# A change to a kernel

A Trainium2 kernel in Tile. Each change is traced through the code before it is run; then its result is given, and at the end why.

## The reference

~~~python
import math
import jax, jax.numpy as jnp
from jax import lax
import numpy as np
D_MODEL = 2048
BATCH = 1
SEQ = 256
DEPTH = 1
N_MEM = 256
D_MIX = D_MODEL
D_CONV = 3 * D_MIX // 8
D_POOL = 3 * D_MIX // 8
D_XATT = D_MIX // 4
CONV_HEAD_DIM = 128
CONV_HEADS = D_CONV // CONV_HEAD_DIM
CONV_WIDTH = 3
POOL_WINDOWS = (2, 4, 8, 16)
POOL_GROUPS = len(POOL_WINDOWS)
POOL_GROUP_DIM = D_POOL // POOL_GROUPS
XATT_HEADS = 4
XATT_HEAD_DIM = D_XATT // XATT_HEADS
D_FF = ((8 * D_MODEL // 3 + 255) // 256) * 256
FFN_CONV_WIDTH = 3
D_IN = 3 * D_CONV + D_POOL + D_XATT
EPS = 1e-6
kernel_name = "hybrid_conv_pool_memxattn_block"
def rmsnorm(x, g):
    xf = x.astype(jnp.float32)
    y = xf * lax.rsqrt(jnp.mean(xf * xf, axis=-1, keepdims=True) + EPS)
    return (y * g.astype(jnp.float32)).astype(x.dtype)
def causal_dwconv(u, w):
    k = w.shape[0]
    s = u.shape[1]
    up = jnp.pad(u, ((0, 0), (k - 1, 0), (0, 0)))
    out = w[k - 1] * u
    for j in range(k - 1):
        out = out + w[j] * up[:, j:j + s]
    return out
def causal_pool_minus_self(v):
    s = v.shape[1]
    vf = v.astype(jnp.float32)
    c = jnp.pad(jnp.cumsum(vf, axis=1), ((0, 0), (1, 0), (0, 0), (0, 0)))
    t = jnp.arange(s, dtype=jnp.float32)[None, :, None]
    outs = []
    for g, k in enumerate(POOL_WINDOWS):
        cg = c[:, :, g]
        hi = cg[:, 1:]
        lo = jnp.pad(cg[:, :s + 1 - k], ((0, 0), (k - 1, 0), (0, 0)))
        cnt = jnp.minimum(t + 1.0, float(k))
        outs.append((hi - lo) / cnt - vf[:, :, g])
    return jnp.stack(outs, axis=2).astype(v.dtype)
def setup_inputs(seed: int = 0) -> dict:
    key = jax.random.key(seed)
    ks = jax.random.split(key, 18)
    f32 = jnp.float32
    nrm = lambda k, shape, scale: (jax.random.normal(k, shape, f32) * scale)
    gain = lambda k, shape: 1.0 + 0.05 * jax.random.normal(k, shape, f32)
    L = DEPTH
    return {
        "x": jax.random.normal(ks[0], (BATCH, SEQ, D_MODEL), f32),
        "mem": jax.random.normal(ks[1], (BATCH, N_MEM, D_MODEL), f32),
        "g_mix": gain(ks[2], (L, D_MODEL)),
        "g_mem": gain(ks[3], (L, D_MODEL)),
        "w_in": nrm(ks[4], (L, D_MODEL, D_IN), D_MODEL ** -0.5),
        "conv_w": nrm(ks[5], (L, CONV_WIDTH, D_CONV), CONV_WIDTH ** -0.5),
        "pool_w": nrm(ks[6], (L, POOL_GROUPS, POOL_GROUP_DIM, POOL_GROUP_DIM), POOL_GROUP_DIM ** -0.5),
        "pool_scale": gain(ks[7], (L, D_POOL)),
        "w_kv": nrm(ks[8], (L, D_MODEL, 2 * D_XATT), D_MODEL ** -0.5),
        "w_out": nrm(ks[9], (L, D_MIX, D_MODEL), D_MIX ** -0.5),
        "g_ffn": gain(ks[10], (L, D_MODEL)),
        "w_up": nrm(ks[11], (L, D_MODEL, 2 * D_FF), D_MODEL ** -0.5),
        "ffn_conv_w": nrm(ks[12], (L, FFN_CONV_WIDTH, 2 * D_FF), FFN_CONV_WIDTH ** -0.5),
        "ffn_conv_b": nrm(ks[13], (L, 2 * D_FF), 0.01),
        "w_down": nrm(ks[14], (L, D_FF, D_MODEL), D_FF ** -0.5),
        "g_final": gain(ks[15], (D_MODEL,)),
    }
def reference(x, mem, g_mix, g_mem, w_in, conv_w, pool_w, pool_scale, w_kv, w_out,
              g_ffn, w_up, ffn_conv_w, ffn_conv_b, w_down, g_final):
    b, s, _ = x.shape
    split_pts = [D_CONV, 2 * D_CONV, 3 * D_CONV, 3 * D_CONV + D_POOL]
    att_scale = 1.0 / math.sqrt(XATT_HEAD_DIM)
    for l in range(DEPTH):
        h = rmsnorm(x, g_mix[l])
        z = h @ w_in[l]
        cb, cc, cx, pv, q = jnp.split(z, split_pts, axis=-1)
        conv_out = cb * causal_dwconv(cc * cx, conv_w[l])
        pooled = causal_pool_minus_self(pv.reshape(b, s, POOL_GROUPS, POOL_GROUP_DIM))
        pool_out = jnp.einsum('bsgc,gcd->bsgd', pooled, pool_w[l]).reshape(b, s, D_POOL)
        pool_out = pool_out * pool_scale[l]
        m = rmsnorm(mem, g_mem[l])
        kv = m @ w_kv[l]
        k, v = jnp.split(kv, 2, axis=-1)
        k = k.reshape(b, N_MEM, XATT_HEADS, XATT_HEAD_DIM)
        v = v.reshape(b, N_MEM, XATT_HEADS, XATT_HEAD_DIM)
        qh = q.reshape(b, s, XATT_HEADS, XATT_HEAD_DIM)
        scores = jnp.einsum('bshd,bmhd->bhsm', qh, k).astype(jnp.float32) * att_scale
        probs = jax.nn.softmax(scores, axis=-1).astype(x.dtype)
        att = jnp.einsum('bhsm,bmhd->bshd', probs, v).reshape(b, s, D_XATT)
        mix = jnp.concatenate([conv_out, pool_out, att], axis=-1)
        x = x + mix @ w_out[l]
        h = rmsnorm(x, g_ffn[l])
        u = causal_dwconv(h @ w_up[l], ffn_conv_w[l]) + ffn_conv_b[l]
        gate, val = jnp.split(u, 2, axis=-1)
        x = x + (jax.nn.silu(gate) * val) @ w_down[l]
    return rmsnorm(x, g_final)
_drawn_inputs = setup_inputs
def setup_inputs(seed=0):
    import zlib
    import numpy as np
    out = dict(_drawn_inputs(seed))
    spreads = {}
    factors = {'g_mem': 8.0, 'ffn_conv_b': 22.53, 'pool_scale': 7.343, 'g_ffn': 4.476}
    for name, (base, spread) in spreads.items():
        noise = np.random.default_rng([zlib.crc32(name.encode()), seed]).standard_normal(out[name].shape)
        drawn = base * np.exp(spread * noise) if base else spread * noise
        out[name] = __import__('jax').numpy.asarray(drawn.astype(out[name].dtype))
    for name, factor in factors.items():
        out[name] = (out[name] * factor).astype(out[name].dtype)
    return out
~~~

## The kernel

This version passes the check below.

~~~python
import math
from contextlib import ExitStack
import concourse.bass as bass
import concourse.tile as tile
from concourse import mybir
from concourse._compat import with_exitstack
from concourse.masks import make_identity
F32 = mybir.dt.float32
F32R = mybir.dt.float32r
AF = mybir.ActivationFunctionType
ALU = mybir.AluOpType
AX = mybir.AxisListType
P = 128
EPS = 1e-6
WINDOWS = (2, 4, 8, 16)
@with_exitstack
def kernel_body(
    ctx: ExitStack,
    tc: tile.TileContext,
    x, mem, g_mix, g_mem, w_in, conv_w, pool_w, pool_scale, w_kv, w_out,
    g_ffn, w_up, ffn_conv_w, ffn_conv_b, w_down, g_final,
    out,
):
    nc = tc.nc
    S, D = x.shape[1], x.shape[2]
    KC = D // P
    TB = S // P
    NCONV = conv_w.shape[2] // P
    NPOOL = pool_scale.shape[1] // P
    NX = w_kv.shape[2] // 2 // P
    DFF = w_down.shape[1]
    NF = DFF // P
    assert S == 256 and mem.shape[1] == S and KC % 8 == 0 and NF % 2 == 0
    x, mem, out = x[0], mem[0], out[0]
    w_in, w_kv, w_out, w_up, w_down = w_in[0], w_kv[0], w_out[0], w_up[0], w_down[0]
    cpool = ctx.enter_context(tc.tile_pool(name="cpool", bufs=1))
    apool = ctx.enter_context(tc.tile_pool(name="apool", bufs=3))
    wpool = ctx.enter_context(tc.tile_pool(name="wpool", bufs=3))
    spool = ctx.enter_context(tc.tile_pool(name="spool", bufs=2))
    psum = ctx.enter_context(tc.tile_pool(name="psum", bufs=8, space=bass.MemoryType.PSUM))
    def bank(name):
        return psum.tile([P, 512], F32, tag="bank", name=name)
    ident = cpool.tile([P, P], F32, name="ident")
    make_identity(nc, ident)
    ones = cpool.tile([P, P], F32, name="ones")
    nc.gpsimd.memset(ones, 1.0)
    col = {}
    n_cols = 3 * KC + 3 * NCONV + NPOOL + 4 * 2 * NF
    cols = cpool.tile([P, n_cols], F32, name="cols")
    def columns(parts, at, queue):
        n = sum(v.shape[0] for _, v in parts)
        st = spool.tile([P, P], F32, tag="stage", name=f"stage_{at}")
        r = 0
        for name, v in parts:
            queue.dma_start(st[r : r + v.shape[0], :], v)
            col.setdefault(name, at + r)
            r += v.shape[0]
        pt = bank(f"pcol_{at}")
        nc.tensor.transpose(pt[:, :n], st[:n, :], ident[:n, :n])
        nc.vector.tensor_copy(cols[:, at : at + n], pt[:, :n])
        return at + n
    rows = lambda v: v.rearrange("(r c) -> r c", c=P)
    at = columns(
        [
            ("g_mem", rows(g_mem[0])),
            ("g_mix", rows(g_mix[0])),
            ("g_ffn", rows(g_ffn[0])),
            ("conv_w", conv_w[0].rearrange("j (r c) -> (j r) c", c=P)),
            ("pool_scale", rows(pool_scale[0])),
        ],
        0,
        nc.scalar,
    )
    def cvec(name, i):
        c = col[name] + i
        return cols[:, c : c + 1]
    def src_a(w, k0, nk, c0, ncol):
        return w[k0 * P : (k0 + nk) * P, c0 : c0 + ncol].rearrange("(k p) c -> p k c", p=P)
    stream = []
    loaded, split = {}, {}
    state = {"load": 0, "split": 0, "use": 0}
    LOAD_AHEAD, SPLIT_AHEAD = 3, 2
    def load(i):
        src, nk, ncol, pieces = stream[i]
        raw = wpool.tile([P, nk, ncol], F32, tag="raw", name=f"raw_{i}")
        step = nk // pieces
        for j in range(0, nk, step):
            nc.sync.dma_start(raw[:, j : j + step, :], src[:, j : j + step, :])
        loaded[i] = raw
    def split_tile(i):
        src, nk, ncol, pieces = stream[i]
        raw = loaded.pop(i)
        hi = wpool.tile([P, nk, ncol], F32R, tag="hi", name=f"hi_{i}")
        lo = wpool.tile([P, nk, ncol], F32R, tag="lo", name=f"lo_{i}")
        step = nk // pieces
        for j in range(0, nk, step):
            s = slice(j, j + step)
            nc.scalar.activation(hi[:, s, :], raw[:, s, :], AF.Copy)
            nc.vector.tensor_tensor(
                lo[:, s, :], raw[:, s, :], hi[:, s, :].bitcast(F32), op=ALU.subtract
            )
        split[i] = (hi, lo)
    def advance(n_load, n_split):
        while state["load"] < min(n_load, len(stream)):
            load(state["load"])
            state["load"] += 1
        while state["split"] < min(n_split, len(stream)):
            split_tile(state["split"])
            state["split"] += 1
    def next_tile():
        i = state["use"]
        state["use"] += 1
        advance(i + 1 + LOAD_AHEAD, i + 1 + SPLIT_AHEAD)
        return split.pop(i)
    UNITS = []
    n_units = NF // 2
    UNITS = [8, 7, n_units - 17, 2]
    D_UP = DFF
    def plan_a(w, c0, halves=(0, 1), pieces=1):
        for h in halves:
            stream.append((src_a(w, h * 8, 8, c0, 256), 8, 256, pieces))
    def plan_b(w, k0, nk, c0, ncol, per):
        for k in range(k0, k0 + nk, per):
            stream.append((src_a(w, k, per, c0, ncol), per, ncol, 1))
    COL_POOL = 3 * NCONV * P
    COL_Q = COL_POOL + NPOOL * P
    in_units = [COL_Q, COL_Q + 256]
    for j in range(0, NCONV, 2):
        in_units += [(NCONV + j) * P, (2 * NCONV + j) * P, j * P]
    in_units += [COL_POOL + j * P for j in range(0, NPOOL, 2)]
    plan_a(w_kv, 0, pieces=2)
    plan_a(w_kv, 256)
    plan_b(w_kv, 0, KC, NX * P, NX * P, 4)
    for c0 in in_units:
        plan_a(w_in, c0)
    for n2 in range(2):
        plan_b(w_out, 0, KC, n2 * 1024, 1024, 2)
    group_of = []
    u0 = 0
    for n in UNITS:
        group_of.append((u0, n))
        u0 += n
    sched = []
    for gi, (a, n) in enumerate(group_of):
        first = a if gi == 0 else a + 1
        for u in range(first, a + n):
            sched.append(("up", u, gi))
        if gi + 1 < len(group_of):
            sched.append(("up", a + n, gi + 1))
        sched.append(("down", gi, None))
    for what, a, b in sched:
        if what == "up" and a == 0:
            for h in (0, 1):
                plan_a(w_up, 0, (h,))
                plan_a(w_up, D_UP, (h,))
        elif what == "up":
            plan_a(w_up, a * 256)
            plan_a(w_up, D_UP + a * 256)
        else:
            a0, n = group_of[a]
            for n2 in range(2):
                plan_b(w_down, a0 * 2, n * 2, n2 * 1024, 1024, 2)
    def transpose_in(xt, actT, gname, ks, nm):
        for k in ks[::2]:
            pt = bank(f"pt_{nm}_{k}")
            for kk in range(2):
                for tb in range(TB):
                    o = kk * S + tb * P
                    nc.tensor.transpose(
                        pt[:, o : o + P], xt[:, tb, (k + kk) * P : (k + kk + 1) * P], ident
                    )
            for kk in range(2):
                g = cvec(gname, k + kk)
                s = pt[:, kk * S : (kk + 1) * S]
                nc.scalar.activation(actT[:, k + kk, :S], s, AF.Copy, scale=g)
                nc.vector.scalar_tensor_tensor(
                    actT[:, k + kk, S:], s, g, actT[:, k + kk, :S].bitcast(F32),
                    op0=ALU.mult, op1=ALU.subtract,
                )
    def rstd_of(ssq, nm):
        n = ssq.shape[1]
        v = spool.tile([P, n], F32, tag="nv", name=f"v_{nm}")
        r = spool.tile([P, n], F32, tag="nr", name=f"r_{nm}")
        t = spool.tile([P, n], F32, tag="nt", name=f"t_{nm}")
        nc.vector.tensor_scalar(v, ssq, 1.0 / D, EPS, op0=ALU.mult, op1=ALU.add)
        nc.scalar.activation(t, v, AF.Sqrt)
        nc.vector.reciprocal(r, t)
        nc.vector.tensor_tensor(t, r, r, op=ALU.mult)
        nc.vector.tensor_tensor(t, t, v, op=ALU.mult)
        nc.vector.tensor_scalar(t, t, -0.5, 1.5, op0=ALU.mult, op1=ALU.add)
        nc.vector.tensor_tensor(r, r, t, op=ALU.mult)
        return r
    def row_of(r, nm):
        dg = spool.tile([P, TB, P], F32, tag="w1k", name=f"dg_{nm}", bufs=6)
        pr = bank(f"prow_{nm}")
        for tb in range(TB):
            nc.vector.tensor_scalar(dg[:, tb, :], ident, r[:, tb : tb + 1], None, op0=ALU.mult)
            nc.tensor.matmul(
                pr[:, tb * P : (tb + 1) * P], ones, dg[:, tb, :], start=True, stop=True
            )
        row = cpool.tile([P, S], F32, name=f"row_{nm}")
        nc.vector.tensor_copy(row, pr[:, :S])
        return row
    def sumsq(xt, nm):
        ssq = spool.tile([P, TB], F32, tag="ssq", name=f"ssq_{nm}")
        for tb in range(TB):
            junk = wpool.tile([P, D], F32, tag="hi", name=f"junk_{nm}_{tb}")
            nc.scalar.activation(
                junk, xt[:, tb, :], AF.Square, accum_out=ssq[:, tb : tb + 1]
            )
        return ssq
    def mm_a(ps, wt, actT, k0, nk, first, last):
        hi, lo = wt
        for kk in range(nk):
            k = k0 + kk
            for mi in range(2):
                c = slice(mi * P, (mi + 1) * P)
                nc.tensor.matmul(
                    ps[mi], hi[:, kk, c], actT[:, k, :], start=first and kk == 0, stop=False
                )
                nc.tensor.matmul(
                    ps[mi][:, S:], lo[:, kk, c], actT[:, k, :S],
                    start=False, stop=last and kk == nk - 1,
                )
    def unit_a(actT, nm):
        ps = [bank(f"pa_{nm}_{mi}") for mi in range(2)]
        for h in range(2):
            mm_a(ps, next_tile(), actT, h * 8, 8, h == 0, h == 1)
        return ps
    def gather(ps, row, o):
        nc.scalar.activation(o, ps[:, S:], AF.Copy)
        nc.vector.tensor_tensor(o, ps[:, :S], o, op=ALU.add)
        nc.vector.tensor_tensor(o, o, row, op=ALU.mult)
    def mm_b(ps, wt, actT, ks, tbs, first, last):
        hi, lo = wt
        nk = len(ks)
        nn = hi.shape[2] // 512
        for kk, k in enumerate(ks):
            for tb in tbs:
                ah = actT[:, k, tb * P : (tb + 1) * P]
                al = actT[:, k, S + tb * P : S + (tb + 1) * P]
                f, l = first and kk == 0, last and kk == nk - 1
                for n in range(nn):
                    c = slice(n * 512, (n + 1) * 512)
                    nc.tensor.matmul(ps[tb][n], ah, hi[:, kk, c], start=f, stop=False)
                for n in range(nn):
                    c = slice(n * 512, (n + 1) * 512)
                    nc.tensor.matmul(ps[tb][n], ah, lo[:, kk, c], start=False, stop=False)
                for n in range(nn):
                    c = slice(n * 512, (n + 1) * 512)
                    nc.tensor.matmul(ps[tb][n], al, hi[:, kk, c], start=False, stop=l)
    memt = apool.tile([P, TB, D], F32, tag="act", name="memt")
    xt = cpool.tile([P, TB, D], F32, name="xt")
    mem_v = mem.rearrange("(t p) d -> p t d", p=P)
    x_v = x.rearrange("(t p) d -> p t d", p=P)
    q4 = D // 4
    nc.sync.dma_start(memt[:, :, :q4], mem_v[:, :, :q4])
    advance(1, 0)
    for c in range(1, 4):
        nc.sync.dma_start(memt[:, :, c * q4 : (c + 1) * q4], mem_v[:, :, c * q4 : (c + 1) * q4])
    advance(2, 1)
    mT = apool.tile([P, KC, 2 * S], F32R, tag="act", name="mT")
    transpose_in(memt, mT, "g_mem", range(0, 8), "mem")
    psk = [bank(f"pk_0_{mi}") for mi in range(2)]
    mm_a(psk, next_tile(), mT, 0, 8, True, False)
    transpose_in(memt, mT, "g_mem", range(8, 16), "mem")
    mm_a(psk, next_tile(), mT, 8, 8, False, True)
    ssq_m = sumsq(memt, "mem")
    r_m = rstd_of(ssq_m, "mem")
    nc.sync.dma_start(xt, x_v)
    psk2 = unit_a(mT, "k1")
    row_m = row_of(r_m, "mem")
    misc = apool.tile([P, 8192], F32, tag="act", name="misc")
    kT = misc[:, 0:1024].rearrange("p (h s) -> p h s", s=S)
    vv = misc[:, 1024:2048].rearrange("p (t d) -> p t d", d=NX * P)
    qT = misc[:, 2048:3072].rearrange("p (h s) -> p h s", s=S)
    rcnt = misc[:, 3072:4096].rearrange("p (g s) -> p g s", s=S)
    wp = misc[:, 4096 : 4096 + 2304].rearrange("p (t k c) -> p t k c", t=2, k=3)
    for i, ps in enumerate(psk + psk2):
        gather(ps, row_m, kT[:, i, :])
    psv = [[bank(f"pv_{tb}")] for tb in range(TB)]
    for i in range(KC // 4):
        mm_b(psv, next_tile(), mT, range(i * 4, i * 4 + 4), range(TB), i == 0, i == KC // 4 - 1)
    for tb in range(TB):
        nc.scalar.activation(vv[:, tb, :], psv[tb][0], AF.Copy, scale=r_m[:, tb : tb + 1])
    c_w = ffn_conv_w[0].rearrange("j (r c) -> (j r) c", c=P)
    c_b = rows(ffn_conv_b[0])
    nrow = c_w.shape[0]
    r = 0
    col["ffn_conv_w"] = at
    while r < nrow:
        n = min(P, nrow - r)
        at = columns([("ffn_conv_w", c_w[r : r + n])], at, nc.sync)
        r += n
    at = columns([("ffn_conv_b", c_b)], at, nc.sync)
    nc.gpsimd.memset(wp, 0.0)
    G = pool_w.shape[2]
    H = G - P
    for t in range(2):
        a, b = pool_w[0, 2 * t], pool_w[0, 2 * t + 1]
        nc.sync.dma_start(wp[:, t, 0, :G], a[:P])
        nc.sync.dma_start(wp[:H, t, 1, :G], a[P:])
        nc.sync.dma_start(wp[H:, t, 1, G:], b[:H])
        nc.sync.dma_start(wp[:, t, 2, G:], b[H:])
    cnt = spool.tile([P, S], F32, tag="w1k", name="cnt", bufs=6)
    nc.gpsimd.iota(cnt, [[1, S]], base=1, channel_multiplier=0, allow_small_or_imprecise_dtypes=True)
    for g, k in enumerate(WINDOWS):
        nc.vector.tensor_scalar(rcnt[:, g, :], cnt, float(k), None, op0=ALU.min)
    nc.vector.reciprocal(rcnt, rcnt)
    hT = apool.tile([P, KC, 2 * S], F32R, tag="act", name="hT")
    transpose_in(xt, hT, "g_mix", range(KC), "x")
    ssq_x = sumsq(xt, "x")
    r_x = rstd_of(ssq_x, "x")
    row_x = row_of(r_x, "x")
    mixT = apool.tile([P, KC, 2 * S], F32R, tag="act", name="mixT")
    def to_mix(c, src):
        nc.scalar.activation(mixT[:, c, :S], src, AF.Copy)
        nc.vector.tensor_tensor(
            mixT[:, c, S:], src, mixT[:, c, :S].bitcast(F32), op=ALU.subtract
        )
    scale = 1.0 / math.sqrt(P)
    att = {}
    def att_scores(h):
        ps = bank(f"psc_{h}")
        for b in range(TB):
            nc.tensor.matmul(
                ps[:, b * S : (b + 1) * S], qT[:, h, b * P : (b + 1) * P], kT[:, h, :],
                start=True, stop=True,
            )
        pv = ps.rearrange("p (b m) -> p b m", b=TB)
        mx = spool.tile([P, TB], F32, tag="mx", name=f"mx_{h}")
        nc.vector.tensor_reduce(mx, pv, axis=AX.X, op=ALU.max)
        nc.vector.tensor_scalar(mx, mx, -scale, None, op0=ALU.mult)
        pr = spool.tile([P, TB, S], F32, tag="w2k", name=f"probs_{h}")
        sm = spool.tile([P, TB], F32, tag="sm", name=f"sm_{h}")
        for b in range(TB):
            nc.scalar.activation(
                pr[:, b, :], pv[:, b, :], AF.Exp, bias=mx[:, b : b + 1], scale=scale,
                accum_out=sm[:, b : b + 1],
            )
        nc.vector.reciprocal(sm, sm)
        for b in range(TB):
            nc.vector.tensor_scalar(
                pr[:, b, :], pr[:, b, :], sm[:, b : b + 1], None, op0=ALU.mult
            )
        att[h] = pr
    def att_transpose(h):
        pr = att[h]
        pt = bank(f"ppt_{h}")
        for c in range(TB):
            for b in range(TB):
                o = c * S + b * P
                nc.tensor.transpose(pt[:, o : o + P], pr[:, b, c * P : (c + 1) * P], ident)
        pT = spool.tile([P, TB, S], F32, tag="w2k", name=f"probsT_{h}")
        nc.scalar.activation(pT.rearrange("p c s -> p (c s)"), pt, AF.Copy)
        att[h] = pT
    def att_values(h):
        pT = att.pop(h)
        ps = bank(f"pat_{h}")
        for c in range(TB):
            nc.tensor.matmul(
                ps[:, :S], vv[:, c, h * P : (h + 1) * P], pT[:, c, :],
                start=c == 0, stop=c == TB - 1,
            )
        o = spool.tile([P, S], F32, tag="w1k", name=f"atto_{h}", bufs=6)
        nc.scalar.activation(o, ps[:, :S], AF.Copy)
        to_mix(NCONV + NPOOL + h, o)
    steps = []
    for h in range(NX):
        for f in (att_scores, att_transpose, att_values):
            steps.append((f, h))
    def att_step():
        if steps:
            f, h = steps.pop(0)
            f(h)
    for i in range(2):
        ps = unit_a(hT, f"q{i}")
        for mi in range(2):
            gather(ps[mi], row_x, qT[:, 2 * i + mi, :])
    for j in range(0, NCONV, 2):
        ps_c = unit_a(hT, f"cc{j}")
        att_step()
        gt = []
        for mi in range(2):
            t = spool.tile([P, S], F32, tag="w1k", name=f"cc_{j + mi}", bufs=6)
            gather(ps_c[mi], row_x, t)
            gt.append(t)
        ps_x = unit_a(hT, f"cx{j}")
        att_step()
        cv = []
        for mi in range(2):
            u = spool.tile([P, S + 2], F32, tag="hpad", name=f"cu_{j + mi}", bufs=4)
            nc.gpsimd.memset(u[:, :2], 0.0)
            gather(ps_x[mi], row_x, u[:, 2:])
            nc.vector.tensor_tensor(u[:, 2:], u[:, 2:], gt[mi], op=ALU.mult)
            t = spool.tile([P, S], F32, tag="w1k", name=f"cv_{j + mi}", bufs=6)
            w = [cvec("conv_w", t_ * NCONV + j + mi) for t_ in range(3)]
            nc.scalar.activation(t, u[:, 2:], AF.Copy, scale=w[2])
            for s in (1, 0):
                nc.vector.scalar_tensor_tensor(
                    t, u[:, s : s + S], w[s], t, op0=ALU.mult, op1=ALU.add
                )
            cv.append(t)
        ps_b = unit_a(hT, f"cb{j}")
        att_step()
        for mi in range(2):
            t = spool.tile([P, S], F32, tag="w1k", name=f"cb_{j + mi}", bufs=6)
            gather(ps_b[mi], row_x, t)
            nc.vector.tensor_tensor(t, t, cv[mi], op=ALU.mult)
            to_mix(j + mi, t)
    PAD = 16
    pooled = []
    for j in range(0, NPOOL, 2):
        ps = unit_a(hT, f"pv{j}")
        att_step()
        for mi in range(2):
            i = j + mi
            v = spool.tile([P, PAD + S], F32, tag="hpad", name=f"pool_v{i}", bufs=4)
            nc.gpsimd.memset(v[:, :PAD], 0.0)
            gather(ps[mi], row_x, v[:, PAD:])
            c0, c1 = i * P, (i + 1) * P
            spans = []
            c = c0
            while c < c1:
                e = min(c1, (c // G + 1) * G)
                spans.append((c - c0, e - c0, c // G))
                c = e
            o = misc[:, 6400 + i * S : 6400 + (i + 1) * S]
            cur = v
            level = 0
            top = spans[-1][2]
            for g in range(top + 1):
                sh = 1 << g
                nxt = spool.tile([P, PAD + S], F32, tag="hpad", name=f"pool_s{i}_{g}", bufs=4)
                nc.gpsimd.tensor_copy(nxt[:, :PAD], v[:, :PAD])
                nc.gpsimd.tensor_tensor(
                    nxt[:, PAD:], cur[:, PAD:], cur[:, PAD - sh : PAD - sh + S], op=ALU.add
                )
                cur = nxt
                for a, b, gg in spans:
                    if gg == g:
                        nc.vector.tensor_tensor(
                            o[a:b], cur[a:b, PAD:], rcnt[a:b, g, :], op=ALU.mult
                        )
                        nc.vector.tensor_tensor(o[a:b], o[a:b], v[a:b, PAD:], op=ALU.subtract)
            pooled.append(o)
    while steps:
        att_step()
    advance(state["use"] + LOAD_AHEAD, state["use"] + SPLIT_AHEAD)
    for t in range(NPOOL // 3):
        for m in range(3):
            ks = [k for k in range(3) if abs(k - m) < 2]
            ps = bank(f"ppool_{t}_{m}")
            for k in ks:
                nc.tensor.matmul(
                    ps[:, :S], wp[:, t, k, m * P : (m + 1) * P], pooled[t * 3 + k],
                    start=k == ks[0], stop=k == ks[-1],
                )
            c = NCONV + t * 3 + m
            sc = cvec("pool_scale", t * 3 + m)
            nc.scalar.activation(mixT[:, c, :S], ps[:, :S], AF.Copy, scale=sc)
            nc.vector.scalar_tensor_tensor(
                mixT[:, c, S:], ps[:, :S], sc, mixT[:, c, :S].bitcast(F32),
                op0=ALU.mult, op1=ALU.subtract,
            )
    h2T = apool.tile([P, KC, 2 * S], F32R, tag="act", name="h2T")
    ssq4 = cpool.tile([P, TB, 4], F32, name="ssq4")
    def add_in(ps, n, tbs, nm, square=None):
        for nn in range(2):
            for tb in tbs:
                c = slice((n + nn) * 512, (n + nn + 1) * 512)
                nc.vector.tensor_tensor(xt[:, tb, c], ps[tb][nn], xt[:, tb, c], op=ALU.add)
                if square is not None:
                    junk = spool.tile([P, 512], F32, tag="w2k", name=f"jk_{nm}_{n + nn}_{tb}")
                    nc.scalar.activation(
                        junk, xt[:, tb, c], AF.Square,
                        accum_out=square[:, tb, n + nn : n + nn + 1],
                    )
    order = list(range(KC))
    for n2 in range(2):
        ps = [[bank(f"po_{n2}_{tb}_{n}") for n in range(2)] for tb in range(TB)]
        for i in range(KC // 2):
            mm_b(ps, next_tile(), mixT, order[2 * i : 2 * i + 2], range(TB), i == 0, i == KC // 2 - 1)
            if n2 == 1 and i == 1:
                transpose_in(xt, h2T, "g_ffn", range(0, 8), "x2")
        add_in(ps, n2 * 2, range(TB), f"o{n2}", ssq4)
    row_2 = None
    u_tiles = {}
    def up_matmul(u):
        if u:
            return [unit_a(h2T, f"g{u}"), unit_a(h2T, f"v{u}")]
        ps = [[bank(f"pu0_{w}_{mi}") for mi in range(2)] for w in range(2)]
        for h in range(2):
            if h == 1:
                transpose_in(xt, h2T, "g_ffn", range(8, 16), "x2")
            for w in range(2):
                mm_a(ps[w], next_tile(), h2T, h * 8, 8, h == 0, h == 1)
        return ps
    def up_finish(ps, u, w):
        outs = []
        for mi in range(2):
            m = w * NF + u * 2 + mi
            hp = spool.tile([P, S + 2], F32, tag="hpad", name=f"h_{u}_{w}_{mi}", bufs=4)
            nc.gpsimd.memset(hp[:, :2], 0.0)
            gather(ps[mi], row_2, hp[:, 2:])
            t = spool.tile([P, S], F32, tag="w1k", name=f"t_{u}_{w}_{mi}", bufs=6)
            cw = [cvec("ffn_conv_w", j * 2 * NF + m) for j in range(3)]
            nc.scalar.activation(
                t, hp[:, 2:], AF.Identity, bias=cvec("ffn_conv_b", m), scale=cw[2]
            )
            for s in (1, 0):
                nc.vector.scalar_tensor_tensor(
                    t, hp[:, s : s + S], cw[s], t, op0=ALU.mult, op1=ALU.add
                )
            if w == 0:
                nc.scalar.activation(t, t, AF.Silu)
            outs.append(t)
        return outs
    def up(u, gi):
        nonlocal row_2
        if gi not in u_tiles:
            u_tiles[gi] = apool.tile([P, 16, 2 * S], F32R, tag="act", name=f"u_{gi}")
        ut = u_tiles[gi]
        base = group_of[gi][0]
        if u == 0:
            ps_g, ps_v = up_matmul(0)
            ssq2 = spool.tile([P, TB], F32, tag="ssq", name="ssq_2")
            nc.vector.tensor_reduce(ssq2, ssq4, axis=AX.X, op=ALU.add)
            row_2 = row_of(rstd_of(ssq2, "x2"), "x2")
            gates = up_finish(ps_g, u, 0)
        else:
            ps_g = unit_a(h2T, f"g{u}")
            gates = up_finish(ps_g, u, 0)
            ps_v = unit_a(h2T, f"v{u}")
        vals = up_finish(ps_v, u, 1)
        for mi in range(2):
            c = (u - base) * 2 + mi
            nc.vector.tensor_tensor(gates[mi], gates[mi], vals[mi], op=ALU.mult)
            nc.scalar.activation(ut[:, c, :S], gates[mi], AF.Copy)
            nc.vector.tensor_tensor(
                ut[:, c, S:], gates[mi], ut[:, c, :S].bitcast(F32), op=ALU.subtract
            )
    gfin = None
    for what, a, b in sched:
        if what == "up":
            up(a, b)
            continue
        gi = a
        ut = u_tiles[gi]
        nk = group_of[gi][1] * 2
        last_group = gi == len(group_of) - 1
        for n2 in range(2):
            ps = [[bank(f"pd_{gi}_{n2}_{tb}_{n}") for n in range(2)] for tb in range(TB)]
            if not last_group:
                for i in range(nk // 2):
                    mm_b(ps, next_tile(), ut, (2 * i, 2 * i + 1), range(TB), i == 0, i == nk // 2 - 1)
                add_in(ps, n2 * 2, range(TB), f"d{gi}")
            else:
                tiles = [next_tile() for _ in range(nk // 2)]
                for tb in range(TB):
                    for i, wt in enumerate(tiles):
                        mm_b(ps, wt, ut, (2 * i, 2 * i + 1), (tb,), i == 0, i == nk // 2 - 1)
                    add_in(ps, n2 * 2, (tb,), f"d{gi}", ssq4)
                    if n2 == 1:
                        if gfin is None:
                            gfin = wpool.tile([P, D], F32, tag="raw", name="gfin")
                            nc.sync.dma_start(gfin, g_final[None, :].to_broadcast([P, D]))
                        s1 = spool.tile([P, 1], F32, tag="s1", name=f"s1_{tb}")
                        nc.vector.tensor_reduce(s1, ssq4[:, tb, :], axis=AX.X, op=ALU.add)
                        rf = rstd_of(s1, f"f{tb}")
                        for c in range(2):
                            cs = slice(c * 1024, (c + 1) * 1024)
                            nc.vector.scalar_tensor_tensor(
                                xt[:, tb, cs], xt[:, tb, cs], rf[:, 0:1], gfin[:, cs],
                                op0=ALU.mult, op1=ALU.mult,
                            )
                            nc.sync.dma_start(out[tb * P : (tb + 1) * P, cs], xt[:, tb, cs])
_INS = [
    "x", "mem", "g_mix", "g_mem", "w_in", "conv_w", "pool_w", "pool_scale", "w_kv", "w_out",
    "g_ffn", "w_up", "ffn_conv_w", "ffn_conv_b", "w_down", "g_final",
]
_OUTS = [((1, 256, 2048), "float32")]
def kernel(**inputs):
    import numpy as _np
    import concourse.bacc as _bacc
    import concourse.tile as _tile
    from concourse import mybir as _mybir
    from concourse.bass_utils import run_bass_kernel_spmd as _run
    nc = _bacc.Bacc("TRN2", target_bir_lowering=False, num_devices=1)
    arrays, args = {}, []
    for name in _INS:
        a = _np.ascontiguousarray(inputs[name])
        arrays[f"in_{name}_dram"] = a
        args.append(nc.dram_tensor(f"in_{name}_dram", a.shape, _mybir.dt.from_np(a.dtype), kind="ExternalInput").ap())
    for i, (shape, dtype) in enumerate(_OUTS):
        dt = _mybir.dt.from_np(_np.dtype(dtype))
        args.append(nc.dram_tensor(f"out_{i}_dram", shape, dt, kind="ExternalOutput").ap())
    with _tile.TileContext(nc) as tc:
        kernel_body(tc, *args)
    r = _run(nc, [arrays], core_ids=[0])
    got = tuple(r.results[0][f"out_{i}_dram"] for i in range(len(_OUTS)))
    return got[0]
~~~

## The check

Each version is built for the chip and then run in the instruction-level simulator with its race detector on. The run must end, and the outputs must be finite and agree with the reference within bounds. A version can fail by a data race, a semaphore race, a deadlock, NaN or inf, wrong values, a read of memory that it has not written, or a refusal by the build. The simulator fills memory that was never written with NaN and refuses most reads of bytes that still belong to an earlier tile. Tile gives a tile its slot at its first write; tiles of one tag take their slots in the order in which the code first writes them, while other ready work may be reordered; a deadlock over slots is found when the kernel is built.

## Change 1, to the kernel above

~~~diff
--- before.py
+++ after.py
@@ -60,17 +60,7 @@
         nc.vector.tensor_copy(cols[:, at : at + n], pt[:, :n])
         return at + n
     rows = lambda v: v.rearrange("(r c) -> r c", c=P)
-    at = columns(
-        [
-            ("g_mem", rows(g_mem[0])),
-            ("g_mix", rows(g_mix[0])),
-            ("g_ffn", rows(g_ffn[0])),
-            ("conv_w", conv_w[0].rearrange("j (r c) -> (j r) c", c=P)),
-            ("pool_scale", rows(pool_scale[0])),
-        ],
-        0,
-        nc.scalar,
-    )
+    at = columns([("g_mem", rows(g_mem[0]))], 0, nc.scalar)
     def cvec(name, i):
         c = col[name] + i
         return cols[:, c : c + 1]
@@ -80,11 +70,13 @@
     loaded, split = {}, {}
     state = {"load": 0, "split": 0, "use": 0}
     LOAD_AHEAD, SPLIT_AHEAD = 3, 2
-    def load(i):
+    def load(i, between=None):
         src, nk, ncol, pieces = stream[i]
         raw = wpool.tile([P, nk, ncol], F32, tag="raw", name=f"raw_{i}")
         step = nk // pieces
         for j in range(0, nk, step):
+            if between is not None:
+                between(j // step)
             nc.sync.dma_start(raw[:, j : j + step, :], src[:, j : j + step, :])
         loaded[i] = raw
     def split_tile(i):
@@ -125,11 +117,11 @@
     COL_POOL = 3 * NCONV * P
     COL_Q = COL_POOL + NPOOL * P
     in_units = [COL_Q, COL_Q + 256]
+    in_units += [COL_POOL + j * P for j in range(0, NPOOL, 2)]
     for j in range(0, NCONV, 2):
         in_units += [(NCONV + j) * P, (2 * NCONV + j) * P, j * P]
-    in_units += [COL_POOL + j * P for j in range(0, NPOOL, 2)]
-    plan_a(w_kv, 0, pieces=2)
-    plan_a(w_kv, 256)
+    for k in range(0, KC, 4):
+        stream.append((src_a(w_kv, k, 4, 0, NX * P), 4, NX * P, 2))
     plan_b(w_kv, 0, KC, NX * P, NX * P, 4)
     for c0 in in_units:
         plan_a(w_in, c0)
@@ -213,7 +205,7 @@
         hi, lo = wt
         for kk in range(nk):
             k = k0 + kk
-            for mi in range(2):
+            for mi in range(len(ps)):
                 c = slice(mi * P, (mi + 1) * P)
                 nc.tensor.matmul(
                     ps[mi], hi[:, kk, c], actT[:, k, :], start=first and kk == 0, stop=False
@@ -231,68 +223,84 @@
         nc.scalar.activation(o, ps[:, S:], AF.Copy)
         nc.vector.tensor_tensor(o, ps[:, :S], o, op=ALU.add)
         nc.vector.tensor_tensor(o, o, row, op=ALU.mult)
-    def mm_b(ps, wt, actT, ks, tbs, first, last):
+    def mm_b(ps, wt, actT, ks, tbs, first, last, ns=None):
         hi, lo = wt
         nk = len(ks)
-        nn = hi.shape[2] // 512
+        ns = range(hi.shape[2] // 512) if ns is None else ns
         for kk, k in enumerate(ks):
             for tb in tbs:
                 ah = actT[:, k, tb * P : (tb + 1) * P]
                 al = actT[:, k, S + tb * P : S + (tb + 1) * P]
                 f, l = first and kk == 0, last and kk == nk - 1
-                for n in range(nn):
+                for n in ns:
                     c = slice(n * 512, (n + 1) * 512)
                     nc.tensor.matmul(ps[tb][n], ah, hi[:, kk, c], start=f, stop=False)
-                for n in range(nn):
+                for n in ns:
                     c = slice(n * 512, (n + 1) * 512)
                     nc.tensor.matmul(ps[tb][n], ah, lo[:, kk, c], start=False, stop=False)
-                for n in range(nn):
+                for n in ns:
                     c = slice(n * 512, (n + 1) * 512)
                     nc.tensor.matmul(ps[tb][n], al, hi[:, kk, c], start=False, stop=l)
     memt = apool.tile([P, TB, D], F32, tag="act", name="memt")
     xt = cpool.tile([P, TB, D], F32, name="xt")
     mem_v = mem.rearrange("(t p) d -> p t d", p=P)
     x_v = x.rearrange("(t p) d -> p t d", p=P)
-    q4 = D // 4
-    nc.sync.dma_start(memt[:, :, :q4], mem_v[:, :, :q4])
-    advance(1, 0)
-    for c in range(1, 4):
-        nc.sync.dma_start(memt[:, :, c * q4 : (c + 1) * q4], mem_v[:, :, c * q4 : (c + 1) * q4])
-    advance(2, 1)
+    for i in range(KC // 4):
+        def mem_piece(j, i=i):
+            c = slice((i * 2 + j) * 2 * P, (i * 2 + j + 1) * 2 * P)
+            nc.sync.dma_start(memt[:, :, c], mem_v[:, :, c])
+        if i < LOAD_AHEAD:
+            load(i, mem_piece)
+            state["load"] = i + 1
+        else:
+            mem_piece(0)
+            mem_piece(1)
     mT = apool.tile([P, KC, 2 * S], F32R, tag="act", name="mT")
-    transpose_in(memt, mT, "g_mem", range(0, 8), "mem")
-    psk = [bank(f"pk_0_{mi}") for mi in range(2)]
-    mm_a(psk, next_tile(), mT, 0, 8, True, False)
-    transpose_in(memt, mT, "g_mem", range(8, 16), "mem")
-    mm_a(psk, next_tile(), mT, 8, 8, False, True)
-    ssq_m = sumsq(memt, "mem")
-    r_m = rstd_of(ssq_m, "mem")
-    nc.sync.dma_start(xt, x_v)
-    psk2 = unit_a(mT, "k1")
-    row_m = row_of(r_m, "mem")
+    psk = [bank(f"pk_{mi}") for mi in range(NX)]
+    transpose_in(memt, mT, "g_mem", range(0, 2), "mem")
+    advance(0, 1)
+    for i in range(KC // 4):
+        wt = next_tile()
+        for j in range(2):
+            k = i * 4 + j * 2
+            if k:
+                transpose_in(memt, mT, "g_mem", range(k, k + 2), "mem")
+            hi, lo = wt
+            jj = slice(j * 2, j * 2 + 2)
+            mm_a(psk, (hi[:, jj, :], lo[:, jj, :]), mT, k, 2, k == 0, k == KC - 2)
+    at = columns(
+        [
+            ("g_mix", rows(g_mix[0])),
+            ("g_ffn", rows(g_ffn[0])),
+            ("conv_w", conv_w[0].rearrange("j (r c) -> (j r) c", c=P)),
+            ("pool_scale", rows(pool_scale[0])),
+        ],
+        at,
+        nc.sync,
+    )
+    for c in range(4):
+        cs = slice(c * D // 4, (c + 1) * D // 4)
+        nc.sync.dma_start(xt[:, :, cs], x_v[:, :, cs])
+    r_m = rstd_of(sumsq(memt, "mem"), "mem")
     misc = apool.tile([P, 8192], F32, tag="act", name="misc")
     kT = misc[:, 0:1024].rearrange("p (h s) -> p h s", s=S)
     vv = misc[:, 1024:2048].rearrange("p (t d) -> p t d", d=NX * P)
     qT = misc[:, 2048:3072].rearrange("p (h s) -> p h s", s=S)
     rcnt = misc[:, 3072:4096].rearrange("p (g s) -> p g s", s=S)
     wp = misc[:, 4096 : 4096 + 2304].rearrange("p (t k c) -> p t k c", t=2, k=3)
-    for i, ps in enumerate(psk + psk2):
-        gather(ps, row_m, kT[:, i, :])
     psv = [[bank(f"pv_{tb}")] for tb in range(TB)]
+    hT = apool.tile([P, KC, 2 * S], F32R, tag="act", name="hT")
     for i in range(KC // 4):
         mm_b(psv, next_tile(), mT, range(i * 4, i * 4 + 4), range(TB), i == 0, i == KC // 4 - 1)
+        if i == 0:
+            row_m = row_of(r_m, "mem")
+            for h in range(NX):
+                gather(psk[h], row_m, kT[:, h, :])
+        transpose_in(xt, hT, "g_mix", range(i * 4, i * 4 + 4), "x")
     for tb in range(TB):
         nc.scalar.activation(vv[:, tb, :], psv[tb][0], AF.Copy, scale=r_m[:, tb : tb + 1])
-    c_w = ffn_conv_w[0].rearrange("j (r c) -> (j r) c", c=P)
-    c_b = rows(ffn_conv_b[0])
-    nrow = c_w.shape[0]
-    r = 0
-    col["ffn_conv_w"] = at
-    while r < nrow:
-        n = min(P, nrow - r)
-        at = columns([("ffn_conv_w", c_w[r : r + n])], at, nc.sync)
-        r += n
-    at = columns([("ffn_conv_b", c_b)], at, nc.sync)
+    r_x = rstd_of(sumsq(xt, "x"), "x")
+    mixT = apool.tile([P, KC, 2 * S], F32R, tag="act", name="mixT")
     nc.gpsimd.memset(wp, 0.0)
     G = pool_w.shape[2]
     H = G - P
@@ -305,14 +313,10 @@
     cnt = spool.tile([P, S], F32, tag="w1k", name="cnt", bufs=6)
     nc.gpsimd.iota(cnt, [[1, S]], base=1, channel_multiplier=0, allow_small_or_imprecise_dtypes=True)
     for g, k in enumerate(WINDOWS):
-        nc.vector.tensor_scalar(rcnt[:, g, :], cnt, float(k), None, op0=ALU.min)
-    nc.vector.reciprocal(rcnt, rcnt)
-    hT = apool.tile([P, KC, 2 * S], F32R, tag="act", name="hT")
-    transpose_in(xt, hT, "g_mix", range(KC), "x")
-    ssq_x = sumsq(xt, "x")
-    r_x = rstd_of(ssq_x, "x")
-    row_x = row_of(r_x, "x")
-    mixT = apool.tile([P, KC, 2 * S], F32R, tag="act", name="mixT")
+        nc.gpsimd.memset(rcnt[:, g, :], 1.0 / k)
+    nc.vector.reciprocal(cnt[:, : WINDOWS[-1]], cnt[:, : WINDOWS[-1]])
+    for g, k in enumerate(WINDOWS):
+        nc.vector.tensor_copy(rcnt[:, g, :k], cnt[:, :k])
     def to_mix(c, src):
         nc.scalar.activation(mixT[:, c, :S], src, AF.Copy)
         nc.vector.tensor_tensor(
@@ -375,39 +379,10 @@
             f(h)
     for i in range(2):
         ps = unit_a(hT, f"q{i}")
+        if i == 0:
+            row_x = row_of(r_x, "x")
         for mi in range(2):
             gather(ps[mi], row_x, qT[:, 2 * i + mi, :])
-    for j in range(0, NCONV, 2):
-        ps_c = unit_a(hT, f"cc{j}")
-        att_step()
-        gt = []
-        for mi in range(2):
-            t = spool.tile([P, S], F32, tag="w1k", name=f"cc_{j + mi}", bufs=6)
-            gather(ps_c[mi], row_x, t)
-            gt.append(t)
-        ps_x = unit_a(hT, f"cx{j}")
-        att_step()
-        cv = []
-        for mi in range(2):
-            u = spool.tile([P, S + 2], F32, tag="hpad", name=f"cu_{j + mi}", bufs=4)
-            nc.gpsimd.memset(u[:, :2], 0.0)
-            gather(ps_x[mi], row_x, u[:, 2:])
-            nc.vector.tensor_tensor(u[:, 2:], u[:, 2:], gt[mi], op=ALU.mult)
-            t = spool.tile([P, S], F32, tag="w1k", name=f"cv_{j + mi}", bufs=6)
-            w = [cvec("conv_w", t_ * NCONV + j + mi) for t_ in range(3)]
-            nc.scalar.activation(t, u[:, 2:], AF.Copy, scale=w[2])
-            for s in (1, 0):
-                nc.vector.scalar_tensor_tensor(
-                    t, u[:, s : s + S], w[s], t, op0=ALU.mult, op1=ALU.add
-                )
-            cv.append(t)
-        ps_b = unit_a(hT, f"cb{j}")
-        att_step()
-        for mi in range(2):
-            t = spool.tile([P, S], F32, tag="w1k", name=f"cb_{j + mi}", bufs=6)
-            gather(ps_b[mi], row_x, t)
-            nc.vector.tensor_tensor(t, t, cv[mi], op=ALU.mult)
-            to_mix(j + mi, t)
     PAD = 16
     pooled = []
     for j in range(0, NPOOL, 2):
@@ -444,10 +419,7 @@
                         )
                         nc.vector.tensor_tensor(o[a:b], o[a:b], v[a:b, PAD:], op=ALU.subtract)
             pooled.append(o)
-    while steps:
-        att_step()
-    advance(state["use"] + LOAD_AHEAD, state["use"] + SPLIT_AHEAD)
-    for t in range(NPOOL // 3):
+    def pool_out(t):
         for m in range(3):
             ks = [k for k in range(3) if abs(k - m) < 2]
             ps = bank(f"ppool_{t}_{m}")
@@ -463,6 +435,52 @@
                 mixT[:, c, S:], ps[:, :S], sc, mixT[:, c, :S].bitcast(F32),
                 op0=ALU.mult, op1=ALU.subtract,
             )
+    for j in range(0, NCONV, 2):
+        ps_c = unit_a(hT, f"cc{j}")
+        if j == 0:
+            pool_out(0)
+            pool_out(1)
+        att_step()
+        gt = []
+        for mi in range(2):
+            t = spool.tile([P, S], F32, tag="w1k", name=f"cc_{j + mi}", bufs=6)
+            gather(ps_c[mi], row_x, t)
+            gt.append(t)
+        ps_x = unit_a(hT, f"cx{j}")
+        att_step()
+        cv = []
+        for mi in range(2):
+            u = spool.tile([P, S + 2], F32, tag="hpad", name=f"cu_{j + mi}", bufs=4)
+            nc.gpsimd.memset(u[:, :2], 0.0)
+            gather(ps_x[mi], row_x, u[:, 2:])
+            nc.vector.tensor_tensor(u[:, 2:], u[:, 2:], gt[mi], op=ALU.mult)
+            t = spool.tile([P, S], F32, tag="w1k", name=f"cv_{j + mi}", bufs=6)
+            w = [cvec("conv_w", t_ * NCONV + j + mi) for t_ in range(3)]
+            nc.scalar.activation(t, u[:, 2:], AF.Copy, scale=w[2])
+            for s in (1, 0):
+                nc.vector.scalar_tensor_tensor(
+                    t, u[:, s : s + S], w[s], t, op0=ALU.mult, op1=ALU.add
+                )
+            cv.append(t)
+        ps_b = unit_a(hT, f"cb{j}")
+        att_step()
+        for mi in range(2):
+            t = spool.tile([P, S], F32, tag="w1k", name=f"cb_{j + mi}", bufs=6)
+            gather(ps_b[mi], row_x, t)
+            nc.vector.tensor_tensor(t, t, cv[mi], op=ALU.mult)
+            to_mix(j + mi, t)
+    while steps:
+        att_step()
+    c_w = ffn_conv_w[0].rearrange("j (r c) -> (j r) c", c=P)
+    c_b = rows(ffn_conv_b[0])
+    nrow = c_w.shape[0]
+    r = 0
+    col["ffn_conv_w"] = at
+    while r < nrow:
+        n = min(P, nrow - r)
+        at = columns([("ffn_conv_w", c_w[r : r + n])], at, nc.sync)
+        r += n
+    at = columns([("ffn_conv_b", c_b)], at, nc.sync)
     h2T = apool.tile([P, KC, 2 * S], F32R, tag="act", name="h2T")
     ssq4 = cpool.tile([P, TB, 4], F32, name="ssq4")
     def add_in(ps, n, tbs, nm, square=None):
@@ -476,13 +494,13 @@
                         junk, xt[:, tb, c], AF.Square,
                         accum_out=square[:, tb, n + nn : n + nn + 1],
                     )
-    order = list(range(KC))
+    order = list(range(NCONV, KC)) + list(range(NCONV))
     for n2 in range(2):
         ps = [[bank(f"po_{n2}_{tb}_{n}") for n in range(2)] for tb in range(TB)]
         for i in range(KC // 2):
             mm_b(ps, next_tile(), mixT, order[2 * i : 2 * i + 2], range(TB), i == 0, i == KC // 2 - 1)
-            if n2 == 1 and i == 1:
-                transpose_in(xt, h2T, "g_ffn", range(0, 8), "x2")
+            if n2 == 1 and i in (2, 3):
+                transpose_in(xt, h2T, "g_ffn", range((i - 2) * 4, (i - 1) * 4), "x2")
         add_in(ps, n2 * 2, range(TB), f"o{n2}", ssq4)
     row_2 = None
     u_tiles = {}
@@ -491,10 +509,10 @@
             return [unit_a(h2T, f"g{u}"), unit_a(h2T, f"v{u}")]
         ps = [[bank(f"pu0_{w}_{mi}") for mi in range(2)] for w in range(2)]
         for h in range(2):
-            if h == 1:
-                transpose_in(xt, h2T, "g_ffn", range(8, 16), "x2")
             for w in range(2):
                 mm_a(ps[w], next_tile(), h2T, h * 8, 8, h == 0, h == 1)
+                if h == 0 and w == 0:
+                    transpose_in(xt, h2T, "g_ffn", range(8, 16), "x2")
         return ps
     def up_finish(ps, u, w):
         outs = []
~~~

### Trace

1. Hunks in order.
 - `columns`: the first call takes `g_mem` only; the other four vectors move later.
 - `load` gains a `between` callback.
 - `in_units`: pool blocks go ahead of conv. K weights become four `[P,4,512]` tiles with `pieces` 2.
 - `mm_a` loops over `len(ps)`; `mm_b` gains `ns`.
 - Start: mem pieces interleave with loads. `psk` has four banks. `xt` loads in four pieces. `hT` transposes sit in the V loop.
 - `rcnt` is built by memset, reciprocal and copy. `row_x` moves after q0.
 - The conv loop moves after pooling, and `pool_out(t)` is called at conv `j == 0`. ffn columns move later, and one `advance` is removed.
 - `order` becomes `list(range(NCONV, KC)) + list(range(NCONV))`. h2T transposes move to `i in (2, 3)` and to after the first `mm_a` of `up_matmul(0)`.

2. Columns. The first call has n=16, so `at`=16. The second has 16+16+18+6=56 rows (a stage tile holds 128), so `at`=72. ffn adds 264 and 88, giving 424. `n_cols` = 48+18+6+352 = 424. `g_mem` is written before `transpose_in(memt...)`; `g_mix` is written before the hT transposes in the V loop; `conv_w` and `pool_scale` are written before the conv loop. ffn columns are written before `up_finish`. Every `cvec` name has its writer ahead of it.

3. Startup loads. `pieces` 2 and nk 4 give step 2, so `between` receives 0 and 1. The slices are `(i*2+j)*256`, i=0..3, j=0..1, covering 0..2047. Loads 0..2 fill three `raw` slots, with `state["load"]`=3. `advance(0, 1)` splits tile 0. The first `next_tile` does load 3 (its slot comes from raw_0, whose split readers are already written) and splits 1 and 2. The second does load 4 and split 3; hi_3 needs hi_0's slot, and all matmuls on hi_0 come earlier in the code. No cycle here.

4. K product. `mm_a(psk, (hi[:, jj, :], lo[:, jj, :]), mT, k, 2, k == 0, k == KC - 2)`. First trip: i=0, j=0, k=0, weights 0..1, start on kk=0. Middle: i=2, j=1, k=10, weight rows 8+2..3, correct. Last: k=14, stop at kk=1. `c` reaches 512, the tile width. Each start matmul covers all 512 columns of its own bank. `psk[h]` is head h, as `gather(psk[h], row_m, kT[:, h, :])` takes it. mT k..k+1 is written just before use.

5. PSUM slots. Would four held `psk` banks starve the pool of eight? During the K loop: 4 plus one transpose bank at a time. In the V loop at i=0: psk 4, psv 2, `prow_mem` 1, so 7. The gathers then free four before the hT transposes. In w_out n2=1: four `po` banks plus transposes in banks that the n2=0 `add_in` released. In up 0, the transposes come with only two pu0 banks written. It fits, provided slots are taken from whichever is free; that is how the scheduler allocates. Cyclic slots would make even the old `prow_mem` wait on a held psk bank.

6. apool, three slots. First writes: memt, mT, misc (the kT gather at i=0), hT, mixT. hT needs memt's slot; `sumsq(memt, "mem")` and the transposes are written earlier. mixT is first written by attention values of head 0 in the pool loop, after the last V matmul on mT. h2T is first written at n2=1, i=2, when all hT readers are behind. No slot waits on later code.

7. `hi` slots for junk. After the K loop use=4 and splits reach 5, so hi_4 and hi_5 are live and the third slot serves both mem junks in turn. Before `sumsq(xt, "x")`: use=8, hi_8 and hi_9 live, one slot free. Each is 8192 bytes, as is the weight tile. Closed.

8. `rcnt`. memset 1/k over 256, then `rcnt[:, g, :k]` from the reciprocal of 1..k. This equals 1/min(t+1,k). The reciprocal covers 16 columns, and the largest k is 16. GpSimd writes SBUF only, so the memset is legal.

9. Stream order for w_in: q, q, pool 0/2/4, then cc, cx, cb for each j. The code consumes q0, q1, pv0, pv2, pv4, then cc, cx, cb. These agree. Attention steps: 3 in pool and 9 in conv, 12 in all; qT is complete first. `pool_out(0)` and `pool_out(1)` follow all six `pooled` entries and the `wp` DMAs. hpad still holds v, cur and nxt within four slots.

10. The removed `advance(state["use"] + LOAD_AHEAD, state["use"] + SPLIT_AHEAD)` asks for exactly what the last `next_tile` reached (i+1+3 and i+1+2 with use=i+1), so it did nothing.

11. w_out order. Does the weight stream follow the new `order`? The plan is `plan_b(w_out, 0, KC, n2 * 1024, 1024, 2)`, and no hunk touches it. Inside, `for k in range(k0, k0 + nk, per)` appends `src_a(w, k, per, c0, ncol)`, so tile i carries rows 256i..256i+255, chunks 2i and 2i+1.
 The consumer is `mm_b(ps, next_tile(), mixT, order[2 * i : 2 * i + 2], ...)`. NCONV = 768/128 = 6.
 - i=0: activations chunks 6,7 (pool), weights chunks 0,1 (conv rows).
 - i=4: activations 14,15, weights 8,9.
 - i=5: activations 0,1, weights 10,11.
 - i=7: activations 4,5, weights 14,15.
 No trip pairs equal chunks.

12. Could another line compensate? mixT chunks are written at `j + mi` (conv), `NCONV + t * 3 + m` (pool) and `NCONV + NPOOL + h` (attention): natural order. `mm_b` uses `hi[:, kk, c]` with kk the local index, and `actT[:, k, ...]` with the permuted k. Nothing permutes w_out. The product is therefore mix with permuted channels times w_out, finite but unrelated to `mix @ w_out`. Pool channels carry `pool_scale` times 7.343, so the error in x is at least of the order of x itself and reaches the output through the final norm.

13. h2T timing. At n2=1, i=2 and 3, chunks 0..7 of xt are final from n2=0. Chunks 8..15 are transposed before h=1 reads them, and after `add_in` for n2=1. Ordered, and independent of step 11.

14. Weighing. Slots, banks and first writes close, so the build and the run should end without NaN. The one fault met is the permuted `order` against the unpermuted w_out stream, certain on every schedule. The forecast is finite output that differs from the reference.

Verdict before the run: it gives wrong values (chance of passing: 2 in 100).

### Result

The version gave wrong values.

~~~text
output 0 (1, 256, 2048): relative error 1.402e+00 (under 2e-2 is asked for); farthest at (0, 125, 1727): -4.356806755065918 for 2.852199077606201
~~~

## Trying a fix

Step 11 found this fault. The relative error 1.402e+00, against the 2e-2 asked for, is finite wrong output from permuted `order` meeting the unpermuted `w_out` stream. The stream must deliver chunks 6..15, then 0..5; repairing `plan_b` there keeps the conv-last order.

~~~diff
--- before.py
+++ after.py
@@ -127,5 +127,6 @@
         plan_a(w_in, c0)
     for n2 in range(2):
-        plan_b(w_out, 0, KC, n2 * 1024, 1024, 2)
+        plan_b(w_out, NCONV, KC - NCONV, n2 * 1024, 1024, 2)
+        plan_b(w_out, 0, NCONV, n2 * 1024, 1024, 2)
     group_of = []
     u0 = 0
~~~

With NCONV 6 and KC 16, the two calls append five tiles and then three, eight per half as before. Their first chunks are 6, 8, 10, 12, 14, 0, 2, 4, the same pairs as `order[2 * i : 2 * i + 2]`. Tile shapes, slots and the later stream positions stay unchanged. The remaining risk is a second value error hidden by the first; the other stream orders, column offsets and pooling counts agree on a recount, so a pass is expected. Chance of passing: 95 in 100.

The patched version passed the check.

The run confirms that the patch cures the fault: the stream now brings chunks 6 to 15 and then 0 to 5, as `order` consumes them, and the forecast of a pass held. No other value error exceeds the check's bounds. It adds no wait and gives up no part of the change. The permutation now stands in two places, the plan and `order`. The patched version was not run on a chip.

## Why change 1 failed

A prefetched stream is positional: `next_tile()` hands out tiles in the order in which they were planned, and nothing in a tile names its chunk. The plan and the `ks` given to `mm_b` must therefore list the same chunks in the same order. In the first kernel `order = list(range(KC))` kept the two sides equal.

A chip would compute the same wrong sum, because the operands named by the instructions are wrong; not run.

The trace in hindsight. The forecast was right, and by the true cause. Step 11 decided it by setting the unchanged plan beside the permuted slices, and step 12 shut the way out by showing that `mixT` keeps natural order. The size estimate in step 12, "at least of the order of x itself", was reasoned rather than computed; a failure far outside the bound agrees with it in effect.

The patched version keeps the rest of the change: interleaved loads, four `psk` banks, the slot use of steps 5 to 7, and the h2T timing of step 13. Its pass supports those closures in the build and the simulator only.

To carry over. When a change permutes the order in which an accumulation consumes chunks, check that the prefetched weight stream is planned in the same permutation, pairing the first, a middle and the last trip by chunk number.
